# A change to a kernel

A Trainium2 kernel in raw Bass. Each change is traced through the code before it is run; then its result is given, and at the end why.

## The inputs

From the reference program:

~~~python
D_MODEL = 1024
BATCH = 1
SEQ = 512
DEPTH = 1
CHUNK = 64
MIX_WIDTH = D_MODEL
LRU_WIDTH = MIX_WIDTH // 2
ATT_WIDTH = MIX_WIDTH - LRU_WIDTH
LRU_BLOCKS = 8
LRU_BLOCK_W = LRU_WIDTH // LRU_BLOCKS
CONV_W = 4
LRU_C = 8.0
ATT_HEADS = 8
ATT_HEAD_DIM = ATT_WIDTH // ATT_HEADS
Q_BLOCK = 128
D_FF = -(-8 * D_MODEL // (3 * 256)) * 256
IN_COLS = 2 * LRU_WIDTH + 3 * ATT_WIDTH
EPS = 1e-6
CONV_WIDTH = D_MODEL // 2
CONV_GROUPS = 8
CONV_K = 3
ATTN_HEADS = 8
HEAD_DIM = 64
ATTN_WIDTH = ATTN_HEADS * HEAD_DIM
N_BRANCH = 2
FFN_HIDDEN = 2816
FFN_CONV_K = 3
IN_SPLITS = (CONV_WIDTH, CONV_WIDTH, CONV_WIDTH, ATTN_WIDTH, ATTN_WIDTH, ATTN_WIDTH, ATTN_HEADS, N_BRANCH * D_MODEL)
IN_WIDTH = sum(IN_SPLITS)
_drawn_inputs = setup_inputs
def setup_inputs(seed=0):
    out = dict(first_inputs(seed))
    for name, value in second_inputs(seed + 1).items():
        if name != "x":
            out[name + "_2"] = value
    return out
def setup_inputs(seed=0):
    import zlib
    import numpy as np
    out = dict(_drawn_inputs(seed))
    spreads = {}
    factors = {'b_rg': 8.0,
     'b_ig': 8.0,
     'norm_mix_g_2': 2.859,
     'b_gate_2': 8.0,
     'norm_ffn_g_2': 12.461,
     'norm_f_g_2': 7.704}
    for name, (base, spread) in spreads.items():
        noise = np.random.default_rng([zlib.crc32(name.encode()), seed]).standard_normal(out[name].shape)
        drawn = base * np.exp(spread * noise) if base else spread * noise
        out[name] = __import__('jax').numpy.asarray(drawn.astype(out[name].dtype))
    for name, factor in factors.items():
        out[name] = (out[name] * factor).astype(out[name].dtype)
    return out
~~~

## The kernel

This version passes the check below. Parts that the changes do not touch are left out, as marked.

~~~python
from contextlib import ExitStack
import concourse.bass as bass
from concourse import mybir
F32 = mybir.dt.float32
F32R = mybir.dt.float32r
BF16 = mybir.dt.bfloat16
ALU = mybir.AluOpType
ACT = mybir.ActivationFunctionType
P = 128
TOKENS = 512
D = 1024
DC = D // P
TB = TOKENS // P
WIDTH = 512
# ... lines 15 to 19 left out
EPS = 1e-6
# ... lines 21 to 26 left out
CAUSAL = sum(TOKENS - P * b for b in range(TB))
HALF = TOKENS // 2
KH = FC // 2
KEY_AT = [512, 128, 1024, 0]
QUERY_AT = [896, 1024, 512, 0]
# ... lines 32 to 45 left out
SLABS = []
HOME = []
def _add(w, kind, k0, nk, c0, nc_, home=None):
    SLABS.append((w, kind, k0, nk, c0, nc_))
    HOME.append(home or ("raw", sum(h[0] == "raw" for h in HOME), 0))
    return len(SLABS) - 1
def _cols_a(w, c0, n):
    first = len(SLABS)
    for j in range(n // COLS_A):
        _add(w, "A", 0, DC, c0 + j * COLS_A, COLS_A)
    return first
SUBS = [(0, 4), (4, 4), (8, 3)]
PRODUCTS = [("x", 0, (0, 0), (0, 0)),
            ("x", 1, (0, 1), (0, 1)),
            ("raw", 0, (1, 0), (1, 0)),
            ("x", 2, (1, 1), (0, 0)),
            ("y", 0, (1, 1), (1, 0)),
            ("y", 1, (0, 1), (0, 1)),
# ... lines 64 to 69 stand in the diff
    for place, stage, (kh, nh), _ in PRODUCTS:
        for j, (k0, nk) in enumerate(SUBS):
            _add(w, "B", kh * KH + k0, nk, nh * WIDTH, WIDTH, (place, j, stage) if place != "raw" else None)
    return first
S_LX = _cols_a("w_in", 0, WIDTH)
# ... lines 75 to 110 left out
S_DOWN = _seven("w_ffn_out")
# ... lines 112 to 125 left out
MIX_COLS = [WIDTH, 2 * WIDTH, 0, F_AT + HEADS, F_AT + HEADS + WIDTH, F_AT + HEADS + D, F_AT + HEADS + D + WIDTH]
# ... lines 127 to 142 left out
S_O2 = _cols_a("w_o_2", 0, D)
# ... lines 144 to 171 left out
S_DOWN2 = _seven("w_down_2")
N_SLABS = len(SLABS)
# ... lines 174 to 267 left out
def two_blocks(nc, t, out):
    with ExitStack() as ctx:
        def sb(name, shape, dt=F32, where=None):
            return (where or ctx).enter_context(nc.sbuf_tensor(name, shape, dt))
        def sem(name):
            return ctx.enter_context(nc.semaphore(name))
# ... lines 274 to 291 left out
        small = sb("small", [P, 64])
# ... lines 293 to 382 left out
        xnat = sb("xnat", [P, TB, D], F32, act_scope)
        act_scope.close()
        gain_out = nc.alloc_sbuf_tensor_at("gain_out", [P, D], F32, offset=x_base + 4 * 3 * WIDTH)
        junk = nc.alloc_sbuf_tensor_at("junk", [P, WIDTH], F32, offset=x_base + 4 * 3 * WIDTH + 4 * D)
        f_rows = nc.dram_tensor("f_rows", (HEADS, TOKENS), F32, kind="Internal").ap()
        psum = ctx.enter_context(nc.psum_tensor("psum", [P, 8, TOKENS], F32))
        x_in = [sem(f"x_in{b}") for b in range(TB)]
# ... lines 390 to 410 left out
        slab_done = sem("slab_done")
# ... lines 412 to 436 left out
        product_kept, rest_begun, half_done = sem("product_kept"), sem("rest_begun"), sem("half_done")
        xn_sq, xn_mean = sem("xn_sq"), sem("xn_mean")
# ... lines 439 to 443 left out
        f_stored, negf_in = sem("f_stored"), sem("negf_in")
        gate_pre, gate_ready = sem("gate_pre"), sem("gate_ready")
        s_done, s_max, p_exp, p_ready2, pt_done, pt_ready = sem("s_done"), sem("s_max"), sem("p_exp"), sem("p_ready2"), sem("pt_done"), sem("pt_ready")
        pv2_done = sem("pv2_done")
        up_scaled, up_tap, up_conv, up_silu = sem("up_scaled"), sem("up_tap"), sem("up_conv"), sem("up_silu")
# ... lines 449 to 455 stand in the diff
        def tap_col(tap, chunk):
            return par[:, bass.ds(chunk + (NROWS + tap * 2 * FC), 1)]
        z_sems = {"xz_in": xz_in, "xz_added": xz_added, "rz_in": rz_in, "yz_in": yz_in, "yz_added": yz_added, "second_in": second_in}
        def mix_chain(i):
            place = v2[:, 0:2] if i % 3 == 0 else v2[:, 2:4] if i % 3 == 1 else gc[:, 0:2] if i == 2 else rstd[:, 0:2]
# ... lines 461 to 469 left out
        def xg2_block(kh, th):
            return xg2[:, kh * WC:(kh + 1) * WC, th * HALF:(th + 1) * HALF]
        def home(s, n):
# ... lines 473 to 488 left out
            if s >= S_DOWN2 and (place, at) == ("y", 2):
                return y_last[:, 0:n]
            return (x_buf if place == "x" else y_buf)[at][:, 0:n]
        def landed(s, step=0):
# ... lines 493 to 498 left out
            second = s >= S_DOWN2
# ... lines 500 to 504 left out
        def quarter(n):
            kh, th = PRODUCTS[n // 3][3]
            k0, nk = SUBS[n % 3]
            return hid[:, kh * KH + k0:kh * KH + k0 + nk, th * HALF:(th + 1) * HALF]
        def xg_block(kh, th):
            return xg[:, kh * WC:(kh + 1) * WC, th * HALF:(th + 1) * HALF]
        def part_view(x, n):
            k0, nk = SUBS[n % 3]
            return x[:, k0 * HALF:(k0 + nk) * HALF].rearrange("p (k n) -> p k n", k=nk)
        def down_count(s):
            if S_DOWN <= s < S_K2:
                return s - S_DOWN + 1
            return s - S_DOWN2 + 1 + N_PARTS if s >= S_DOWN2 else 0
# ... lines 518 to 524 left out
        def act_block(x, kh, th):
            return x[:, kh * WC:(kh + 1) * WC, th * HALF:(th + 1) * HALF]
# ... lines 527 to 529 left out
        def hid_block(i, th):
            return hid[:, 2 * i:2 * i + 2, th * HALF:(th + 1) * HALF]
# ... lines 532 to 535 left out
        def _(sp):
            def load_slab(s, i=None):
                w, kind, k0, nk, c0, nc_ = SLABS[s]
# ... lines 539 to 544 left out
                dst = home(s, nk * nc_).rearrange("p (k n) -> p k n", k=nk)
                sp.dma_start(dst, src).then_inc(landed(s)[0], 16)
# ... lines 547 to 654 left out
            for s in range(S_DOWN2, N_SLABS):
# ... lines 656 to 658 left out
                if s == S_DOWN2:
                    sp.wait_ge(w_lo_ready, second_at("p6", LAST - 2) + 1)
                    sp.wait_ge(slab_done, second_at("p3", LAST - 1) + 1)
                if s == S_DOWN2 + 6:
                    sp.wait_ge(w_lo_ready, S_DOWN2)
                if s == S_DOWN2 + 12:
                    sp.wait_ge(slab_done, S_DOWN2)
                if s == S_DOWN2 + 14:
                    sp.wait_ge(xn_turned, 2)
# ... lines 668 to 678 stand in the diff
            g.memset(ident[:], 0.0).then_inc(ident_zeroed, 1)
            pool.wait_ge(ident_zeroed, 1)
            g.affine_select(out=ident[:], in_=ident[:], compare_op=ALU.not_equal, fill=1.0, base=0,
                            pattern=[[-1, P]], channel_multiplier=1).then_inc(ident_set, 1)
            g.memset(ones[:], 1.0).then_inc(const_set, 1)
            g.memset(eps[:, 0:1], EPS).then_inc(const_set, 1)
            g.memset(eps[:, 1:2], EPS * EPS).then_inc(const_set, 1)
# ... lines 686 to 701 left out
            def add_block(s):
                w, _, k0, nk, c0, nc_ = SLABS[s]
                place, at, stage = HOME[s]
                if stage:
                    used = (S_DOWN2 if s >= S_DOWN2 else S_DOWN) + 3 * [p[:2] for p in PRODUCTS].index((place, stage - 1)) + at
                    pool.wait_ge(w_lo_half, down_count(used))
                    pool.wait_ge(w_lo_ready, used + 1)
                    src = t[w][0].rearrange("(k p) n -> p k n", p=P)[:, k0:k0 + nk, c0:c0 + nc_]
                    g.dma_start(home(s, nk * nc_).rearrange("p (k n) -> p k n", k=nk), src,
                                accum_op=ALU.add).then_inc(landed(s)[0], 16)
            n = 0
            for rs in ((N_MIX,), (N_LRU,), (N_ATT,), (N_FFN,), (N_FINAL, N_MIX2)):
                if rs[0] == N_FINAL:
                    for kind, i in UP_ORDER:
                        if kind in NEXT_OF:
                            pool.wait_ge(w_lo_ready, up_at(kind, i) + 1)
                            s = up_at(NEXT_OF[kind], i)
                            w, _, k0, nk, c0, nc_ = SLABS[s]
                            src = t[w][0].rearrange("(k p) n -> p k n", p=P)[:, k0:k0 + nk, c0:c0 + nc_]
                            g.dma_start(home(s, nk * nc_).rearrange("p (k n) -> p k n", k=nk), src,
# ... lines 722 to 738 left out
                if rs[0] == N_FINAL:
                    for kind, i in MIX_ORDER:
                        if kind in NEXT_OF:
                            pool.wait_ge(w_lo_ready, mix_at(kind, i) + 1)
                            s = mix_at(NEXT_OF[kind], i)
                            w, _, k0, nk, c0, nc_ = SLABS[s]
                            src = t[w][0].rearrange("(k p) n -> p k n", p=P)[:, k0:k0 + nk, c0:c0 + nc_]
                            g.dma_start(home(s, nk * nc_).rearrange("p (k n) -> p k n", k=nk), src,
# ... lines 747 to 783 left out
            for kind, i in SECOND_UP_ORDER:
                if kind in NEXT_OF:
                    pool.wait_ge(w_lo_ready, second_at(kind, i) + 1)
                    s = second_at(NEXT_OF[kind], i)
                    w, _, k0, nk, c0, nc_ = SLABS[s]
# ... lines 789 to 794 left out
        def _(act):
# ... lines 796 to 809 left out
            def square(src, scale=1.0):
# ... lines 811 to 813 left out
                A(sq[:, n % 2], src, ACT.Square, scale=scale).then_inc(sq_ready, 1)
                state["sq"] += 1
            def split_act(q, hi, src, gain, free=None):
# ... lines 817 to 819 left out
                A(hi, src, ACT.Copy, scale=gain).then_inc(act_hi_ready, 1)
            def root(r, src):
                act.wait_ge(ssq_done, r + 1)
                A(rstd[:, RSTD_AT[r]], src, ACT.Sqrt, bias=eps[:, 0:1],
                  scale=1.0 / (WIDTH if r in (N_LRU, N_ATT) else D)).then_inc(root_done, 1)
# ... lines 825 to 837 left out
            A(small[:, 0:4], par[:, AT["lru_lambda"]:AT["lru_lambda"] + WC], ACT.Abs).then_inc(lam_abs, 1)
            act.wait_ge(lam_abs, 1)
            A(small[:, 4:8], small[:, 0:4], ACT.Exp, scale=-1.0).then_inc(lam_exp, 1)
            for s in range(0, S_V + 1):
# ... lines 842 to 848 left out
                if 2 <= s < 2 + WC:
# ... lines 850 to 854 left out
                    A(gate_t[:, c % 2], psum[:, b + 2], ACT.Sigmoid, bias=col("b_rg", c)).then_inc(act_step, 1)
                    A(gate_i[:, c % 2], psum[:, b + 3], ACT.Sigmoid, bias=col("b_ig", c)).then_inc(gate_read, 1)
# ... lines 857 to 859 left out
                    A(gate_t[:, c % 2], gate_t[:, c % 2], ACT.Tanh, scale=decay[:, c:c + 1]).then_inc(tanh_done, 1)
                    act.wait_ge(tanh_done, c + 1)
                    A(root_t[:, c % 2], gate_t[:, c % 2], ACT.Sqrt).then_inc(root_t_done, 1)
# ... lines 863 to 866 left out
            def log_part(h):
# ... lines 868 to 872 left out
                A(z, z, ACT.Exp, scale=-1.0).then_inc(act_step, 1)
                act.wait_ge(act_step, WC + h + 1)
                A(z, z, ACT.Ln, bias=1.0).then_inc(z_log, 1)
# ... lines 876 to 918 left out
            for c in range(DC):
                A(xg[:, c], xT[:, c], ACT.Copy, scale=col("norm_ffn", c)).then_inc(xg_ready, 1)
            act.wait_ge(rstd_ready, TURN[N_FFN] + 1)
            for th in range(2):
                for m in range(2):
                    A(rstd[:, 1 + th, m * HALF:(m + 1) * HALF], rstd[:, 0, th * HALF:(th + 1) * HALF], ACT.Copy).then_inc(r_doubled, 1)
# ... lines 925 to 927 left out
            def split_part(n, s_down=S_DOWN):
# ... lines 929 to 933 left out
                if made is not None:
                    act.wait_ge(sum_made, made + n % 3 + 1 + (12 if s_down == S_DOWN2 else 0))
# ... lines 936 to 1005 left out
            for c in range(DC):
                A(xg2[:, c], xT[:, c], ACT.Copy, scale=gain_both[:, c:c + 1]).then_inc(xg_ready, 1)
# ... lines 1008 to 1011 left out
            A(rstd[:, RSTD_AT[N_MIX2]], rstd[:, RSTD_AT[N_MIX2]], ACT.Sqrt, bias=eps[:, 1:2], scale=1.0 / D).then_inc(root_done, 1)
# ... lines 1013 to 1024 left out
            def sigmoids(i, nh):
                n = 2 * (i - FIRST_GATE) + 1 - nh
                act.wait_ge(gate_pre, n + 1)
                for j in range(2):
                    m = 2 * n + j
                    A((gc if m < DC else ga)[:, m % DC], mix_result(i, nh)[:, j], ACT.Sigmoid,
                      bias=col("b_gate_2", m)).then_inc(gate_ready, 1)
# ... lines 1032 to 1037 left out
            A(fsum[:, 1], fsum[:, 1], ACT.Exp, scale=-1.0).then_inc(f_exp, 1)
            act.wait_ge(f_exp, 1)
            A(fsum[:, 1], fsum[:, 1], ACT.Ln, bias=1.0).then_inc(f_ln, 1)
# ... lines 1041 to 1046 left out
            for e in range(S_MIX, S_V2):
# ... lines 1048 to 1052 left out
                if (kind, i) == ("p0", FIRST_GATE):
                    act.wait_ge(pair_made, 2)
                    for c in range(WC):
                        A(conv_u[:, c], conv_p[:, c], ACT.Copy, scale=col("conv_mix_w_2", 2 * WC + c)).then_inc(first_tap, 1)
# ... lines 1057 to 1066 left out
            def exps(h):
                for n, i in enumerate(QUERY_ORDER):
                    act.wait_ge(s_max, TB * h + n + 1)
                    part = probs[:, h % 2, QUERY_AT[i]:QUERY_AT[i] + P * (i + 1)]
                    k = 4 * (h % 2) + i
                    A(part, part, ACT.Exp, bias=small[:, 16 + k:17 + k], scale=-1.0, accum_out=small[:, 32 + k:33 + k]).then_inc(p_exp, 1)
# ... lines 1073 to 1075 left out
            for h in range(HEADS):
# ... lines 1077 to 1081 left out
                if h == 6:
                    act.wait_ge(s_max, 3 * TB)
# ... lines 1084 to 1108 left out
            def first_taps(i, side):
                own, to = (0, 2) if side == 0 else (4, 0)
                for j in range(2):
                    act.wait_ge(up_scaled, 4 * i + 2 * side + j + 1)
                    A(tmp[:, to + j], tmp[:, own + j], ACT.Copy, scale=tap_col(2, 2 * i + side * FC + j)).then_inc(up_tap, 1)
# ... lines 1114 to 1120 left out
            def quarter_hi(q):
                if q == 0:
                    act.wait_ge(xg_ready, 3 * DC)
                    act.wait_ge(half_done, 2)
# ... lines 1125 to 1128 left out
            def keep_second(kind, i):
# ... lines 1130 to 1138 left out
                if kind == "p2":
                    act.wait_ge(*((z_rest, n - 1) if i > SECOND_SEVEN else (sums_lo_ready, 12)))
                    A(ups(i)[:, :, 0:HALF], pair(psum[:, UP_BANK["p2"]]), ACT.Copy).then_inc(z_n0, 1)
            def gate_taps(i):
# ... lines 1143 to 1146 left out
                for j in range(2):
                    A(gate_conv[:, j], gates[:, j], ACT.Copy, scale=tap_col(2, 2 * i + j)).then_inc(up_tap, 1)
            def up_taps(i):
                act.wait_ge(z_n1, PAIRS + i - SECOND_SEVEN + 1)
                act.wait_ge(up_conv, 4 * i)
                for j in range(2):
                    A(hid[:, 2 * i + j], ups(i)[:, j], ACT.Copy, scale=tap_col(2, FC + 2 * i + j)).then_inc(up_tap, 1)
# ... lines 1154 to 1182 left out
            for e in range(S_UP + 2 * SECOND_SEVEN + 1, S_DOWN2):
# ... lines 1184 to 1192 left out
                if (kind, i) == ("up1", LAST):
                    act.wait_ge(slab_done, e + 1)
                    act.wait_ge(up_conv, 4 * (LAST - 1) + 2)
                    for j in range(2):
                        A(gates[:, j], psum[:, LAST_CONV_BANKS[j]], ACT.Copy, scale=tap_col(2, FC + 2 * LAST + j)).then_inc(last_scaled, 1)
# ... lines 1198 to 1209 left out
                if (kind, i) == ("gate1", LAST):
                    act.wait_ge(slab_done, e + 1)
                    for j in range(2):
                        A(hid[:, 2 * LAST + j], psum[:, LAST_GATE_BANKS[j]], ACT.Copy, scale=tap_col(2, 2 * LAST + j)).then_inc(last_scaled, 1)
# ... lines 1214 to 1217 left out
                if (kind, i) == ("p5", LAST - 1):
                    act.wait_ge(slab_done, e + 1)
                    act.wait_ge(up_hidden, 12)
                    for n in range(3):
                        split_part(n, S_DOWN2)
            nc.scalar.preload_act_table(ACT.Sqrt)
            def square_rows(u):
                b, half = UNITS[u]
                act.wait_ge(xn_sum, u + 1)
                if u:
# ... lines 1228 to 1233 stand in the diff
            def scale_row(b):
                half = b // 2
                act.wait_ge(xn_gained, b + 1)
                act.wait_ge(xn_inverse, b + 1)
                part = xnat[:, b, half * WIDTH:(half + 1) * WIDTH]
                A(part, part, ACT.Copy, scale=small[:, 52 + b:53 + b]).then_inc(xn_scaled, 1)
            for n in range(N_PARTS - 1):
                split_w(S_DOWN2 + n + 2)
                split_part(n + 3, S_DOWN2)
                if n in (2, 5):
                    act.wait_ge(up_hidden, 2 * LAST)
                    act.wait_ge(ffn_hidden, 2 * FFN_STEPS + 2)
                    act.wait_ge(slab_done, S_DOWN2 + n + 1)
                    keep_product(PRODUCT_BANK[n // 3], tmp[:, 2 * (n // 3):2 * (n // 3) + 2])
                if n in (1, 4):
                    k = (n - 1) // 3
                    act.wait_ge(xn_turned, k + 1)
                    A(xnat[:, 2 * k:2 * k + 2].rearrange("p b d -> p (b d)"),
                      psum[:, 0:4].rearrange("p b n -> p (b n)"), ACT.Copy).then_inc(xn_ready, 1)
                if n in (9, 15, 18):
                    for u in {9: (0, 1), 15: (2, 3), 18: (4, 5)}[n]:
                        square_rows(u)
                if n == 16:
                    row_root(0)
# ... lines 1258 to 1269 stand in the diff
            steps = {"n": 0, "evicted": 0, "mid": 4 * SECOND_SEVEN}
            def mark(ins):
                steps["n"] += 1
                ins.then_inc(dve_step, 1)
            def settle():
# ... lines 1275 to 1281 left out
            def split_w(s, i=None):
                if s >= N_SLABS:
# ... lines 1284 to 1301 left out
            def finished(s, i=None):
                dve.wait_ge(slab_done, s + 1 + (0 if i is None else 2 * i))
# ... lines 1304 to 1322 left out
            def decay_rate():
                dve.wait_ge(par_ready, 2)
                mark(V.tensor_tensor(gain_both[:, :], par[:, AT["norm_final"]:AT["norm_final"] + DC],
# ... lines 1326 to 1328 left out
                mark(V.tensor_scalar(small[:, 8:12], small[:, 4:8], 2.0, None, ALU.add))
                settle()
                mark(V.reciprocal(small[:, 8:12], small[:, 8:12]))
                settle()
                mark(V.tensor_tensor(small[:, 12:16], small[:, 8:12], small[:, 4:8], ALU.mult))
                settle()
                mark(V.tensor_tensor(small[:, 16:20], small[:, 12:16], small[:, 12:16], ALU.mult))
                settle()
                mark(V.tensor_scalar(small[:, 20:24], small[:, 16:20], 1.0 / 19, None, ALU.mult))
                for k in range(17, 1, -2):
                    settle()
                    mark(V.scalar_tensor_tensor(small[:, 20:24], small[:, 20:24], 1.0 / k, small[:, 16:20], ALU.add, ALU.mult))
                settle()
                mark(V.scalar_tensor_tensor(small[:, 20:24], small[:, 20:24], 1.0, small[:, 12:16], ALU.add, ALU.mult))
                mark(V.tensor_scalar(small[:, 24:28], lam, 0.0, -4.0, ALU.min, ALU.mult))
                settle()
                V.scalar_tensor_tensor(decay[:, :], small[:, 20:24], 8.0, small[:, 24:28], ALU.mult, ALU.add).then_inc(decay_ready, 1)
            def conv(c):
                mark(V.tensor_scalar(xc[:, c], lx[:, c], col("conv_w", 3 * WC + c), col("conv_b", c), ALU.mult, ALU.add))
                for d in range(1, 4):
# ... lines 1349 to 1351 left out
                    if d < 3:
                        mark(ins)
# ... lines 1354 to 1400 left out
            V.tensor_copy(small[:, 32:32 + TB], psum[:, 7, 0:TB]).then_inc(row_read, 1)
# ... lines 1402 to 1423 left out
            for b in (2, 3):
                V.tensor_scalar(v[:, b], bank(S_V + 1, b), small[:, 32 + b:33 + b], None, ALU.mult).then_inc(v_read, 1)
# ... lines 1426 to 1493 left out
            def split_part(n, second=0):
                if n >= N_PARTS:
                    return
                dve.wait_ge(part_hi_ready, n + 1 + N_PARTS * second)
# ... lines 1498 to 1602 left out
            def block_of(kh, th, j):
                k0, nk = SUBS[j]
                return hid[:, kh * KH + k0:kh * KH + k0 + nk, th * HALF:(th + 1) * HALF]
            def make_sum(n, second=0):
# ... lines 1607 to 1610 left out
                dst, one, two = ((k0b, k0b, k1b), (k0a, k0a, k0b), (k1a, k1a, k0a), (k0b, k1b, k0a))[n // 3]
                V.tensor_tensor(dst, one, two, ALU.subtract).then_inc(sum_made, 1)
# ... lines 1613 to 1619 left out
            for n in range(N_PARTS - 1):
# ... lines 1621 to 1637 left out
                if n == 17:
# ... lines 1639 to 1642 left out
                    for m in range(WC):
                        V.tensor_tensor(xT[:, WC + m, HALF:], xT[:, WC + m, HALF:], rest[:, m], ALU.add).then_inc(src_ready, 1)
# ... lines 1645 to 1650 left out
            for m in range(WC):
                pos = WC + m
                if m == 0:
                    dve.wait_ge(half_done, 1)
                if m == 2:
                    finished(S_K2 - 1)
                V.tensor_tensor(xT[:, m, HALF:], psum[:, PRODUCT_BANK[6] + m // 2, m % 2 * HALF:(m % 2 + 1) * HALF],
                                xT[:, m, HALF:], ALU.add).then_inc(src_ready, 1)
# ... lines 1659 to 1710 left out
            V.tensor_copy(small[:, 52:52 + TB], psum[:, bank_of(GROUP[S_K2]) + 3, 0:TB]).then_inc(row_read, 1)
# ... lines 1712 to 1731 left out
            def recombine_mix(kind, i):
# ... lines 1733 to 1741 left out
                if kind == "p2":
                    if i == 0:
                        dve.wait_ge(sums_lo_ready, 8)
                    V.tensor_tensor(b[:, :, 0:HALF], pair(psum[:, UP_BANK["p2"]]), row_factor(0), ALU.mult).then_inc(z_n0, 1)
                if kind == "p3":
# ... lines 1747 to 1751 left out
                    V.tensor_tensor(a[:, :, 0:HALF], pair(psum[:, UP_BANK["p4"]]), pair(rest), ALU.add).then_inc(z_m0, 1)
                    dve.wait_ge(z_m0, n)
                    scaled(a[:, :, 0:HALF], 0)
                if kind == "p5":
# ... lines 1756 to 1758 left out
                    V.tensor_tensor(a[:, :, HALF:], pair(rest), pair(k1), ALU.add).then_inc(z_m1, 1)
                    dve.wait_ge(z_m1, n)
                    scaled(a[:, :, HALF:], 1)
                if kind == "p6":
                    bank6 = OUT_BANKS[0] if i == MIXES - 1 else UP_BANK["p6"]
                    V.tensor_tensor(b[:, :, HALF:], pair(psum[:, bank6]), pair(rest), ALU.subtract).then_inc(z_n1, 1)
                    dve.wait_ge(z_n1, n)
                    scaled(b[:, :, HALF:], 1)
            def out_product(n):
                dve.wait_ge(gate_ready, 2 * (n + 1))
                for j in range(2):
                    ins = V.tensor_tensor(gc[:, 2 * n + j], psum[:, OUT_BANKS[j]], gc[:, 2 * n + j], ALU.mult)
                    ins.then_inc(early_read, 1) if j else mark(ins)
# ... lines 1772 to 1814 left out
            def largest(h):
# ... lines 1816 to 1820 left out
                for n, i in enumerate(QUERY_ORDER):
                    dve.wait_ge(s_done, 3 * h + (1, 2, 2, 3)[n])
                    w = P * (i + 1)
                    V.tensor_tensor_reduce(out=probs[:, h % 2, QUERY_AT[i]:QUERY_AT[i] + w],
                                           in0=head_columns(h)[:, QUERY_AT[i]:QUERY_AT[i] + w], in1=neg_f[:, h, 0:w],
                                           scale=-1.0, scalar=3.0e38, op0=ALU.add, op1=ALU.min,
                                           accum_out=small[:, at + i:at + i + 1]).then_inc(s_max, 1)
            def normalise(h):
                at = 32 + 4 * (h % 2)
                for n, i in enumerate(QUERY_ORDER):
                    dve.wait_ge(p_exp, TB * h + n + 1)
                    mark(V.reciprocal(small[:, at + 8 + i:at + 9 + i], small[:, at + i:at + i + 1]))
                    settle()
                    part = probs[:, h % 2, QUERY_AT[i]:QUERY_AT[i] + P * (i + 1)]
                    V.tensor_scalar(part, part, small[:, at + 8 + i:at + 9 + i], None, ALU.mult).then_inc(p_ready2, 1)
# ... lines 1836 to 1839 left out
            for b in (2, 3):
                V.tensor_scalar(v2[:, b], bank(S_V2 + 1, b), small[:, 52 + b:53 + b], None, ALU.mult).then_inc(v_read, 1)
# ... lines 1842 to 1948 left out
            def recombine_second(kind, i):
                n = PAIRS + i - SECOND_SEVEN + 1
                if kind == "p3":
# ... lines 1952 to 1957 left out
                    V.tensor_tensor(gates[:, :, 0:HALF], pair(psum[:, UP_BANK["p4"]]), pair(rest_2), ALU.add).then_inc(z_m0, 1)
                if kind == "p5":
# ... lines 1960 to 1962 left out
                    V.tensor_tensor(gates[:, :, HALF:], pair(rest_2), pair(kept_1), ALU.add).then_inc(z_m1, 1)
                if kind == "p6":
                    b = LAST_GATE_BANKS[0] if i == LAST - 1 else UP_BANK["p6"]
                    V.tensor_tensor(ups(i)[:, :, HALF:], pair(psum[:, b]), pair(rest_2), ALU.subtract).then_inc(z_n1, 1)
# ... lines 1967 to 2003 left out
            for e in range(S_UP + 2 * SECOND_SEVEN + 1, S_DOWN2):
                kind, i = SECOND_UP_ORDER[e - S_UP]
                finished(e)
# ... lines 2007 to 2039 left out
            split_w(S_DOWN2 + 2)
# ... lines 2041 to 2047 left out
            def rows_product(p):
                b = PRODUCT_BANK[p]
                return psum[:, b:b + 2]
            rest, p1, p5 = tmp[:, 4:6], tmp[:, 0:2], tmp[:, 2:4]
            xr = [[xnat[:, 2 * th:2 * th + 2, nh * WIDTH:(nh + 1) * WIDTH] for nh in range(2)] for th in range(2)]
            def gain_early(b):
                half, u = b // 2, (0, 1, 4, 5)[b]
                dve.wait_ge(xn_sq, u + 1)
# ... lines 2056 to 2068 stand in the diff
                                       ALU.mult, ALU.mult).then_inc(xn_out, 1)
            for n in range(N_PARTS - 1):
                if n < 12:
                    make_sum(n, 1)
                finished(S_DOWN2 + n)
                if n:
                    split_w(S_DOWN2 + n + 2)
                split_part(n + 3, 1)
                if n == 8:
                    dve.wait_ge(xn_ready, 1)
                    V.tensor_tensor(xr[0][0], rows_product(2), xr[0][0], ALU.add).then_inc(xn_sum, 2)
                if n == 11:
                    dve.wait_ge(product_kept, 4)
                    V.tensor_tensor(rest, rows_product(3), p1, ALU.subtract).then_inc(rest_begun, 1)
                    dve.wait_ge(rest_begun, 2)
                    dve.wait_ge(xn_ready, 2)
                    mark(V.tensor_tensor(xr[1][1], xr[1][1], p5, ALU.add))
                    settle()
                    mark(V.tensor_tensor(xr[0][1], xr[0][1], rest, ALU.add))
                    dve.wait_ge(gain_in, 16)
                    gain_early(0)
                    gain_early(1)
                if n == 14:
                    settle()
                    V.tensor_tensor(xr[0][1], rows_product(4), xr[0][1], ALU.add).then_inc(xn_sum, 2)
                if n == 16:
                    row_mean(0)
                    row_mean(1)
                if n == 17:
                    mark(V.tensor_tensor(rest, rows_product(5), rest, ALU.add))
                    settle()
# ... lines 2100 to 2122 stand in the diff
            sems = {"evicted": evicted, "lg_ready": lg_ready, "ffn_gate": ffn_gate, "ffn_up": ffn_up,
                    "gate_pre": gate_pre, "src_ready": src_ready, "up_scaled": up_scaled}
            def wait_freed(g, more=0):
                name, count = freed(g)
                pe.wait_ge(sems[name], count + more)
# ... lines 2128 to 2136 left out
            def product(dst, stationary, moving, first, last, after_one=None, after_two=None):
                ins = mm(dst, stationary[0], moving[0], start=first, stop=False)
                if after_one:
                    after_one(ins)
                ins = mm(dst, stationary[0], moving[1], start=False, stop=False)
                if after_two:
                    after_two(ins)
                return mm(dst, stationary[1], moving[0], start=False, stop=last)
            def w_part(s, k, c0, n):
                at = k * SLABS[s][5] + c0
                return w_at(w_hi, s, at, n), w_at(w_lo, s, at, n)
            def act_part(chunk, t0=0, n=TOKENS):
                return act_hi[:, chunk, t0:t0 + n], act_lo[:, chunk, t0:t0 + n]
            def slab_a(s, q=None, part=act_part, order=range(DC), ahead=lambda pos: None, bank=None, half=None):
                wait_w(s)
                b = bank_of(GROUP[s]) if bank is None else bank
                for pos, k in enumerate(order):
# ... lines 2154 to 2156 left out
                    for j in range(SLABS[s][5] // P):
                        ins = product(psum[:, b + j], w_part(s, k, j * P, P), part(k), pos == 0, pos == DC - 1)
# ... lines 2159 to 2161 left out
            def slab_b(s, part, q=None, order=(0, 1, 2, 3), ahead=lambda m: None):
# ... lines 2163 to 2167 left out
                for m in order:
                    ahead(m)
                    for k in range(WC):
                        ins = product(psum[:, b + m], w_part(s, k, m * P, P), part(k), k == 0, k == WC - 1)
                ins.then_inc(slab_done, 1)
            def slab_v(s, part, before=lambda k: None, first=range(TB), ahead=lambda tb: None):
                wait_w(s)
                if part == 0:
                    wait_banks(GROUP[s])
                b = bank_of(GROUP[s])
                for k in range(ROWS_B):
                    before(k)
                    for tb in first if k == 0 else range(TB):
                        if k == 0:
                            ahead(tb)
                        ins = product(psum[:, b + tb], act_part(ROWS_B * part + k, tb * P, P), w_part(s, k, 0, WIDTH),
                                      part == 0 and k == 0, part == 1 and k == ROWS_B - 1)
# ... lines 2185 to 2190 left out
            def turn_row(row, bank):
                for tb in range(TB):
# ... lines 2193 to 2200 left out
            for tb in range(TB):
                pe.wait_ge(x_in[tb], 16)
                for c in range(DC):
# ... lines 2204 to 2206 left out
                    if tb == TB - 1:
# ... lines 2208 to 2245 left out
            def scores_kq(h):
# ... lines 2247 to 2249 left out
                for kb in (1, 3, 0, 2):
# ... lines 2251 to 2253 left out
                    dst = columns(h, KEY_AT[kb], n)
# ... lines 2255 to 2258 left out
            def suffix(h):
                pairs = [(kb, jb) for kb in (0, 1, 3, 2) for jb in range(kb, TB)]
                def part(kb, jb, source, kind):
# ... lines 2262 to 2350 left out
            def seven_up(s, kind, bank, sums=(s_hi, s_lo)):
                for k in range(WC):
# ... lines 2353 to 2357 left out
                    for m in range(2):
                        dst = psum[:, bank, m * HALF:(m + 1) * HALF]
                        wh, wl = w_part(s, k, m * P, P)
# ... lines 2361 to 2421 left out
            def seven_product(n, k, m):
                at, k0 = PRODUCT_BANK[n // 3], SUBS[n % 3][0]
                dst = psum[:, at + m // 2, m % 2 * HALF:(m % 2 + 1) * HALF]
                fresh = n % 3 == 0 and n // 3 not in (2, 4) and k == 0 and m % 2 == 0
                hi, lo = (x[:, (k0 + k) * HALF:(k0 + k + 1) * HALF] for x in (part_hi, part_lo))
                wh, wl = w_part(S_DOWN + n, k, m * P, P)
# ... lines 2428 to 2433 left out
            for n in range(N_PARTS):
# ... lines 2435 to 2446 left out
                nk = SUBS[n % 3][1]
# ... lines 2448 to 2453 left out
                else:
                    wait_w(S_DOWN + n)
                    for m in range(4):
                        for k in range(nk):
                            ins = seven_product(n, k, m)
                        if m == 1:
                            ins.then_inc(half_done, 1)
# ... lines 2461 to 2522 left out
            def scores_qk(h):
# ... lines 2524 to 2527 left out
                for i in QUERY_ORDER:
# ... lines 2529 to 2531 left out
                    dst = columns(h, QUERY_AT[i], n)
                    mm(dst, queries[:, i * P:(i + 1) * P], k2[:, c, 0:n], start=i != 0, stop=False,
                       skip_group_check=True)
                    ins = mm(dst[:, i * P:n], ident_bf[:], mask_qk[:], start=False, stop=True, skip_group_check=True)
                    if i != 2:
                        ins.then_inc(s_done, 1)
            def turn_probs(h):
                pe.wait_ge(s_max, TB * (h + 1))
                for n, i in enumerate(QUERY_ORDER):
                    pe.wait_ge(p_ready2, TB * h + n + 1)
# ... lines 2542 to 2556 left out
            for tb in (2, 3, 0, 1):
# ... lines 2558 to 2560 left out
                for k in range(ROWS_B):
                    ins = product(psum[:, bank_of(GROUP[S_V2]) + tb], act_part(ROWS_B + k, tb * P, P), w_part(S_V2 + 1, k, 0, WIDTH),
# ... lines 2563 to 2567 left out
            def branch_part(m):
# ... lines 2569 to 2571 left out
                for k in range(WC - 1):
                    product(psum[:, bank_of(GROUP[S_OA2]) + m], w_part(S_OA2, k, m * P, P), act_part(WC + k), k == 0, False)
# ... lines 2574 to 2588 left out
            for m in (1, 2, 3, 0):
                for k in range(WC - 1 if m else 0, WC):
                    ins = product(psum[:, bank_of(GROUP[S_OA2]) + m], w_part(S_OA2, k, m * P, P), act_part(WC + k), k == 0, k == WC - 1)
            ins.then_inc(slab_done, 1)
            slab_b(S_OA2 + 1, lambda k: act_part(WC + k))
            for s in range(S_O2, S_UP):
# ... lines 2595 to 2597 left out
                    one_column(bank_of(GROUP[s]) + 2)
                slab_a(s, q=C_M2 if s == S_O2 else None, part=lambda k: (m_hi[:, k], m_lo[:, k]))
            def turn_x(k):
                for tb in range(2):
                    for c in range(DC):
# ... lines 2603 to 2614 stand in the diff
            assert bank_of(GROUP[S_DOWN2]) == bank_of(GROUP[S_DOWN]) == 4
            wait_banks(GROUP[S_UP])
            one_column(bank_of(GROUP[S_UP]) + 2)
            slab_a(S_UP, q=C_UP2, ahead=lambda pos: sum_squares(N_FFN2, bank_of(GROUP[S_UP]) + 3) if pos == DC - 2 else None)
            wait_banks(GROUP[S_UP + 1])
            slab_a(S_UP + 1)
            for s in range(S_UP + 2, S_UP + 2 * SECOND_SEVEN):
                wait_banks(GROUP[s])
                slab_a(s, half=half_done if s == S_UP + 2 * SECOND_SEVEN - 1 else None)
# ... lines 2624 to 2634 left out
            for n in range(N_PARTS):
                wait_half(S_DOWN2 + n)
                pe.wait_ge(part_lo_ready, n + 1 + N_PARTS)
# ... lines 2638 to 2644 left out
                    pe.wait_ge(product_kept, 4)
                if n == 18:
                    pe.wait_ge(rest_begun, 2)
                nk = SUBS[n % 3][1]
                if n < N_PARTS - 1:
# ... lines 2650 to 2663 stand in the diff
                    pe.wait_ge(z_rest2, PAIRS + SECOND_SEVENS)
                    pe.wait_ge(conv_done, WC + 4)
                    turn_x(0)
                if n == 4:
                    pe.wait_ge(xn_ready, 1)
# ... lines 2669 to 2673 left out
def kernel(**inputs):
# ... lines 2675 to 2683 left out
    out = nc.dram_tensor("out", (1, TOKENS, D), F32, kind="ExternalOutput").ap()
# ... lines 2685 to 2687 left out
~~~

## The check

Each version is built for the chip and then run in the instruction-level simulator with its race detector on. The run must end, and the outputs must be finite and agree with the reference within bounds. A version can fail by a data race, a semaphore race, a deadlock, NaN or inf, wrong values, a read of memory that it has not written, or a refusal by the build. The simulator fills memory that was never written with NaN and refuses most reads of bytes that still belong to an earlier tile.

## Change 1, to the kernel above

~~~diff
--- before.py
+++ after.py
@@ -64,6 +64,7 @@
             ("x", 3, (1, 0), (1, 1))]
 N_PARTS = len(PRODUCTS) * len(SUBS)
 PRODUCT_BANK = [4, 6, 4, 0, 6, 2, 0]
+LAST_BANK, LAST_PIECES = 4, [(0, 0, WIDTH), (1, 0, HALF), (1, HALF, HALF)]
 MIX2_ORDER = [4, 5, 6, 7, 0, 1, 2, 3]
 def _seven(w):
     first = len(SLABS)
@@ -449,7 +450,7 @@
         up_mid = sem("up_mid")
         up_hidden = sem("up_hidden")
         xn_gained, xn_scaled = sem("xn_gained"), sem("xn_scaled")
-        xn_inverse = sem("xn_inverse")
+        xn_inverse, xn_rest = sem("xn_inverse"), sem("xn_rest")
         xn_turned, xn_ready, xn_sum, xn_root, xn_out, stored = sem("xn_turned"), sem("xn_ready"), sem("xn_sum"), sem("xn_root"), sem("xn_out"), sem("stored")
         def col(name, j, n=P):
             return par[0:n, AT[name] + j:AT[name] + j + 1]
@@ -668,11 +669,15 @@
                 load_slab(s)
             sp.dma_start(gain_out[:, :], t["norm_f_g_2"].rearrange("(a d) -> a d", a=1).broadcast_to([P, D])).then_inc(gain_in, 16)
             out_rows = out[0].rearrange("(b p) d -> p b d", p=P)
-            for b in range(TB):
+            for b in range(TB - 1):
                 sp.wait_ge(xn_scaled, b + 1)
                 sp.wait_ge(xn_out, b + 1)
                 sp.dma_start(out_rows[:, b, :], xnat[:, b, :]).then_inc(stored, 16)
-            sp.wait_ge(stored, 16 * TB)
+            sp.wait_ge(xn_out, TB)
+            sp.dma_start(out_rows[:, TB - 1, 0:WIDTH], xnat[:, TB - 1, 0:WIDTH]).then_inc(stored, 16)
+            sp.wait_ge(xn_scaled, TB)
+            sp.dma_start(out_rows[:, TB - 1, WIDTH:], xnat[:, TB - 1, WIDTH:]).then_inc(stored, 16)
+            sp.wait_ge(stored, 16 * (TB + 1))
         @block.gpsimd
         def _(pool):
             g = nc.gpsimd
@@ -1228,6 +1233,16 @@
                     act.wait_ge(xn_sq, u)
                 A(junk[:, :], xnat[:, b, half * WIDTH:(half + 1) * WIDTH], ACT.Square,
                   accum_out=small[:, 8 + TB * half + b:9 + TB * half + b]).then_inc(xn_sq, 1)
+            def square_half(q):
+                act.wait_ge(xn_sum, 8 + q)
+                act.wait_ge(xn_sq, 7 + q)
+                A(junk[:, 0:HALF], xnat[:, TB - 1, q * HALF:(q + 1) * HALF], ACT.Square,
+                  accum_out=small[:, 56 + q:57 + q]).then_inc(xn_sq, 1)
+            def last_root(b):
+                act.wait_ge(xn_rest, b - 1)
+                act.wait_ge(xn_sq, 7 if b == 2 else 9)
+                A(small[:, 48 + b:49 + b], small[:, 10:11] if b == 2 else small[:, 57:58], ACT.Sqrt,
+                  bias=small[:, 56 + b:57 + b], scale=1.0 / D).then_inc(xn_root, 1)
             def row_root(b):
                 act.wait_ge(xn_mean, b + 1)
                 A(small[:, 48 + b:49 + b], small[:, 48 + b:49 + b], ACT.Sqrt, bias=eps[:, 0:1], scale=1.0 / D).then_inc(xn_root, 1)
@@ -1258,12 +1273,13 @@
                     row_root(1)
             scale_row(0)
             scale_row(1)
-            for n in range(3):
-                if n < 2:
-                    square_rows(6 + n)
-                if n >= 1:
-                    row_root(n + 1)
-                    scale_row(n + 1)
+            square_rows(6)
+            last_root(2)
+            square_half(0)
+            square_half(1)
+            last_root(3)
+            scale_row(2)
+            scale_row(3)
         @block.vector
         def _(dve):
             V = nc.vector
@@ -2056,13 +2072,14 @@
                 part = xnat[:, b, half * WIDTH:(half + 1) * WIDTH]
                 V.tensor_tensor(part, part, gain_out[:, half * WIDTH:(half + 1) * WIDTH], ALU.mult).then_inc(xn_gained, 1)
             def row_mean(b):
-                dve.wait_ge(xn_sq, (3, 4, 7, 8)[b])
+                dve.wait_ge(xn_sq, b + 3)
                 V.tensor_tensor(small[:, 48 + b:49 + b], small[:, 8 + b:9 + b], small[:, 8 + TB + b:9 + TB + b], ALU.add).then_inc(xn_mean, 1)
-            def row_out(b):
+            def row_inverse(b):
                 dve.wait_ge(xn_root, b + 1)
                 V.reciprocal(small[:, 52 + b:53 + b], small[:, 48 + b:49 + b]).then_inc(xn_inverse, 1)
+            def row_out(b):
                 dve.wait_ge(xn_inverse, b + 1)
-                dve.wait_ge(xn_sum, (3, 4, 7, 8)[b])
+                dve.wait_ge(xn_sum, (3, 4, 7, 9)[b])
                 half = 1 - b // 2
                 part = xnat[:, b, half * WIDTH:(half + 1) * WIDTH]
                 V.scalar_tensor_tensor(part, part, small[:, 52 + b:53 + b], gain_out[:, half * WIDTH:(half + 1) * WIDTH],
@@ -2100,23 +2117,31 @@
                     V.tensor_tensor(xr[1][1], xr[1][1], rest, ALU.add).then_inc(xn_sum, 2)
                     mark(V.tensor_tensor(xr[1][0], xr[1][0], rest, ALU.subtract))
                 if n == 18:
-                    row_out(0)
-                    row_out(1)
+                    for b in range(2):
+                        row_inverse(b)
+                        row_out(b)
                 if n == 19:
                     gain_early(2)
-                    gain_early(3)
+                    dve.wait_ge(xn_sq, 6)
+                    V.tensor_scalar(small[:, 58:59], small[:, 14:15], 1.0 / D, EPS, ALU.mult, ALU.add).then_inc(xn_rest, 1)
+                    mark(V.tensor_scalar(small[:, 59:60], small[:, 15:16], 1.0 / D, EPS, ALU.mult, ALU.add))
                     settle()
-            for n in range(3):
-                if n == 0:
-                    dve.wait_ge(half_done, 3)
-                if n == 1:
-                    finished(N_SLABS - 1)
-                if n < 2:
-                    part = xnat[:, 2 + n, 0:WIDTH]
-                    V.tensor_tensor(part, psum[:, PRODUCT_BANK[6] + n], part, ALU.add).then_inc(xn_sum, 1)
-                if n:
-                    row_mean(n + 1)
-                    row_out(n + 1)
+            def add_last(b, c0, n):
+                part = xnat[:, b, c0:c0 + n]
+                V.tensor_tensor(part, psum[:, LAST_BANK if c0 else PRODUCT_BANK[6] + b - 2, c0:c0 + n], part, ALU.add).then_inc(xn_sum, 1)
+            dve.wait_ge(half_done, 3)
+            add_last(2, 0, WIDTH)
+            gain_early(3)
+            dve.wait_ge(half_done, 4)
+            add_last(3, 0, HALF)
+            finished(N_SLABS - 1)
+            add_last(3, HALF, HALF)
+            row_inverse(2)
+            dve.wait_ge(xn_sq, 8)
+            V.scalar_tensor_tensor(small[:, 59:60], small[:, 56:57], 1.0 / D, small[:, 59:60], ALU.mult, ALU.add).then_inc(xn_rest, 1)
+            row_out(2)
+            row_inverse(3)
+            row_out(3)
         @block.tensor
         def _(pe):
             mm = nc.tensor.matmul
@@ -2603,12 +2628,12 @@
                         ins = nc.tensor.transpose(psum[:, 2 * tb + c // 4, (c % 4) * P:(c % 4 + 1) * P],
                                                   xT[:, c, (2 * k + tb) * P:(2 * k + tb + 1) * P], ident[:])
                 ins.then_inc(xn_turned, 1)
-            def rows_product(n, k, m):
-                dst = psum[:, PRODUCT_BANK[n // 3] + m]
+            def rows_product(n, k, m, c0=0, cols=WIDTH):
+                dst = psum[:, LAST_BANK if c0 else PRODUCT_BANK[n // 3] + m, c0:c0 + cols]
                 fresh = n % 3 == 0 and n // 3 not in (2, 4) and k == 0
                 at = (SUBS[n % 3][0] + k) * HALF + m * P
                 hi, lo = part_hi[:, at:at + P], part_lo[:, at:at + P]
-                wh, wl = w_part(S_DOWN2 + n, k, 0, WIDTH)
+                wh, wl = w_part(S_DOWN2 + n, k, c0, cols)
                 mm(dst, hi, wh, start=fresh, stop=False, skip_group_check=True)
                 mm(dst, hi, wl, start=False, stop=False, skip_group_check=True)
                 return mm(dst, lo, wh, start=False, stop=True, skip_group_check=True)
@@ -2650,14 +2675,14 @@
                     for k in range(nk):
                         if k == nk // 2:
                             wait_w(S_DOWN2 + n)
-                        for m in range(2):
-                            ins = rows_product(n, k, m)
+                        for m, c0, cols in LAST_PIECES if n >= N_PARTS - 3 else ((0, 0, WIDTH), (1, 0, WIDTH)):
+                            ins = rows_product(n, k, m, c0, cols)
                 else:
                     wait_w(S_DOWN2 + n)
-                    for m in range(2):
+                    for m, c0, cols in LAST_PIECES:
                         for k in range(nk):
-                            ins = rows_product(n, k, m)
-                        if m == 0:
+                            ins = rows_product(n, k, m, c0, cols)
+                        if not c0:
                             ins.then_inc(half_done, 1)
                 ins.then_inc(slab_done, 1)
                 if n == 1:
~~~

### Trace

1. Hunks, in order.
- Constants: LAST_BANK = 4; LAST_PIECES (0,0,512), (1,0,256), (1,256,256).
- New semaphore xn_rest.
- SP: block 3 is stored as two half DMAs; final wait stored ≥ 80.
- ACT: new square_half (junk, small 56–57, xn_sum 8/9, xn_sq) and last_root (small 50–51, bias small 58–59).
- ACT tail reordered; row_root(2), row_root(3) and square_rows(7) are gone.
- DVE: row_mean wait is b+3; row_inverse split from row_out; last xn_sum wait is 9.
- DVE tail: small 58, 59; add_last reads banks 0, 1, 4; gain_early(3) moved; half_done 3, 4.
- PE: rows_product takes c0, cols; n = 18, 19, 20 use LAST_PIECES; half_done rises twice at n = 20.

2. PE flags. N_PARTS = 21 and PRODUCT_BANK[6] = 0. At n = 18, k = 0, fresh is true for all three pieces: bank 0 columns 0:512, bank 1 columns 0:256, bank 4 columns 256:512. Does one start clear another open group? The Trainium skill, "PSUM — Partial Sum Buffer", states that a first matmul clears the written bits of its whole bank on the quadrants it writes, and that two open groups in one bank and quadrant cannot both start this way. The pieces sit in banks 0, 1 and 4, one group each. At n = 19 and 20 fresh is false and each piece adds onto its own columns. `w_part(S_DOWN2 + n, k, c0, cols)` gives at = k·512 + 256, 256 columns, matching dst. This closes.

3. Is bank 4 free at n = 18? Earlier users: product 0 (n = 0–2) and product 2 (n = 6–8), both PRODUCT_BANK 4. ACT reads banks 4–5 in keep_product at n = 2; DVE reads them at n == 8, `rows_product(2)`. PE at n == 18 runs `pe.wait_ge(rest_begun, 2)`. DVE raises rest_begun to 2 on completion of its n == 11 instruction, itself behind `product_kept ≥ 4`, which covers the ACT reads. The same PSUM page states that the VectorE queue is strict FIFO, so the n == 8 read was executed ahead of that instruction. Product 4 uses banks 6–7 and product 5 banks 2–3. Bank 4 has no reader left when the new write starts.

4. DVE reads against PE writes. The waits of 2 at quarter_hi and 3 in the old tail agree with half_done = 2 before n = 20. Piece 0 raises it to 3, piece 1 to 4, piece 2 (c0 = 256) raises only slab_done. One instruction carries one increment each. add_last(2,0,512) reads bank 0 after 3, while PE writes banks 1 and 4. add_last(3,0,256) reads bank 0+3−2 = 1 after 4, while PE writes bank 4. add_last(3,256,256) reads bank 4 columns 256:512 after finished(N_SLABS−1). No bank is shared in time, and only written columns are read.

5. xn_sum: 2 at n = 8, 4 at n = 14, 6 at n = 17, then 7, 8, 9 from add_last. square_rows(6) waits 7, square_half waits 8 and 9, row_out waits 7 and 9. UNITS is left out; gain_early's (0,1,4,5) and row_mean's columns place units 4, 5 at blocks 2, 3 upper half (small 14, 15) and unit 6 at block 2 lower half (small 10). xn_sq: 6 after unit 5, 7 after unit 6, 8 and 9 after the halves. square_half(q) waits xn_sq 7+q, ordering the junk rewrites. row_mean now runs only for b = 0, 1, where b+3 = 3, 4 as before.

6. small 58 and 59. At n == 19, `dve.wait_ge(xn_sq, 6)` precedes the reads of small 14 and 15. The printed earlier uses stop at column 55; small has 64 columns. Column 58 is written with xn_rest → 1; last_root(2) waits xn_rest 1 and xn_sq 7, reading small 10 and bias 58. Column 59 is written, marked and settled, then updated in place after `xn_sq ≥ 8` (covers small 56), xn_rest → 2. last_root(3) waits xn_rest 2 and xn_sq 9 (covers small 57). Every new column has a writer before its reader.

7. Arithmetic. Block 2: sqrt(s10/D + s14/D + EPS). Block 3: sqrt(s57/D + s56/D + s15/D + EPS). Both equal the old mean plus eps. The bias is a [128,1] fp32 SBUF column, like `eps[:, 0:1]` in row_root. The square of block 3's lower half is read before row_out(3) scales it: row_out(3) follows xn_root 4, which follows xn_sq 9. For block 2, xn_root 3 follows xn_sq 7.

8. gain_early(3) moved after add_last(2). It waits xn_sq 6 and scales xnat block 3 columns 512:1024, last written at n = 17 and squared by unit 5 under xn_sum 6. add_last(3) touches columns 0:512 only. xn_gained still counts 0, 1, 2, 3 in order, and scale_row(3) waits 4.

9. Deadlock? DVE: add_last ×3 needs PE only. row_inverse(2) needs xn_root 3; ACT gives it after square_rows(6) (xn_sum 7) and last_root(2) (xn_rest 1 from n == 19). DVE then waits xn_sq 8; ACT square_half(0) needs xn_sum 8, already given. xn_rest 2 follows; last_root(3) runs after square_half(1); row_inverse(3) gets xn_root 4. scale_row(2), scale_row(3) need xn_inverse 3, 4, issued without waiting on xn_scaled. The old xn_mean counts 3, 4 vanish with their waits. No cycle appears.

10. Stores. Blocks 0–2 keep both waits. Block 3 lower half is last written by row_out(3), half = 0, and its DMA waits xn_out 4. The upper half is last written by scale_row(3), and its DMA waits xn_scaled 4. ACT's scaling of the upper half may overlap the first DMA, but on disjoint bytes. The Trainium skill, "DMA: Bandwidth & Descriptors", warns that with DMAs sharing a semaphore a partial count proves nothing; the only wait is the full 5·16 = 80. xn_rest has a single incrementing engine and exact waits.

11. Same-engine neighbours. add_last(3) rewrites xr[1][0], marked at n = 17 and settled at n == 19. row_out reads small 52+b after xn_inverse. last_root writes small 50, 51, unread since the attention phase.

12. Weighing. No fault was followed to a failure. The riskiest new access is the PE write into bank 4 at n = 18, closed by `pe.wait_ge(rest_begun, 2)` behind the DVE read at n == 8; a race report there is the remaining possibility. The version is forecast to pass.

Verdict before the run: it passes the check (chance of passing: 80 in 100).

### Result

The version passed the check. It also gave the right result on a Trainium2 chip.

## Why change 1 passed

A near version failed with a data race:

~~~text
PsumBankConflict: PSUM bank conflict (core 0): DVE READ(psum) and the earlier PE WRITE(psum) both use PSUM bank 1, partitions 0-31, and nothing orders them: the earlier instruction is PE instruction #7626 and engine DVE is only synchronized with PE instructions through #7617.
Prior Instruction I-13802 :  PE Matmult out=[dt.float32@psum_set+768:[[4096, 128], [1, 256]]] in=[dt.float32r@w_hi_set+3328:[[4096, 128], [1, 256]], dt.float32r@part_lo_set+2688:[[2816, 128], [1, 128]]] start_tensor_calc=False stop_tensor_calc=True tile_size=(128, 128) tile_position=(0, 0)  update:S[slab_done]++1
[cut]
~~~

From that version to this one:

~~~diff
--- before.py
+++ after.py
@@ -65,4 +65,5 @@
 N_PARTS = len(PRODUCTS) * len(SUBS)
 PRODUCT_BANK = [4, 6, 4, 0, 6, 2, 0]
+LAST_BANK, LAST_PIECES = 4, [(0, 0, WIDTH), (1, 0, HALF), (1, HALF, HALF)]
 MIX2_ORDER = [4, 5, 6, 7, 0, 1, 2, 3]
 def _seven(w):
@@ -2128,5 +2129,5 @@
             def add_last(b, c0, n):
                 part = xnat[:, b, c0:c0 + n]
-                V.tensor_tensor(part, psum[:, PRODUCT_BANK[6] + b - 2, c0:c0 + n], part, ALU.add).then_inc(xn_sum, 1)
+                V.tensor_tensor(part, psum[:, LAST_BANK if c0 else PRODUCT_BANK[6] + b - 2, c0:c0 + n], part, ALU.add).then_inc(xn_sum, 1)
             dve.wait_ge(half_done, 3)
             add_last(2, 0, WIDTH)
@@ -2629,5 +2630,5 @@
                 ins.then_inc(xn_turned, 1)
             def rows_product(n, k, m, c0=0, cols=WIDTH):
-                dst = psum[:, PRODUCT_BANK[n // 3] + m, c0:c0 + cols]
+                dst = psum[:, LAST_BANK if c0 else PRODUCT_BANK[n // 3] + m, c0:c0 + cols]
                 fresh = n % 3 == 0 and n // 3 not in (2, 4) and k == 0
                 at = (SUBS[n % 3][0] + k) * HALF + m * P
@@ -2675,15 +2676,12 @@
                         if k == nk // 2:
                             wait_w(S_DOWN2 + n)
-                        for m in range(2):
-                            ins = rows_product(n, k, m)
+                        for m, c0, cols in LAST_PIECES if n >= N_PARTS - 3 else ((0, 0, WIDTH), (1, 0, WIDTH)):
+                            ins = rows_product(n, k, m, c0, cols)
                 else:
                     wait_w(S_DOWN2 + n)
-                    for k in range(nk):
-                        ins = rows_product(n, k, 0)
-                    ins.then_inc(half_done, 1)
-                    for c0 in (0, HALF):
+                    for m, c0, cols in LAST_PIECES:
                         for k in range(nk):
-                            ins = rows_product(n, k, 1, c0, HALF)
-                        if c0 == 0:
+                            ins = rows_product(n, k, m, c0, cols)
+                        if not c0:
                             ins.then_inc(half_done, 1)
                 ins.then_inc(slab_done, 1)
~~~

The weakest place is the split of block 3's lower half into two pieces of 256 columns. DVE runs `add_last(3, 0, HALF)` after `dve.wait_ge(half_done, 4)`, while PE still writes the second piece, which raises only slab_done. The Trainium skill, "PSUM — Partial Sum Buffer", gives the rule: two engines in one bank and quadrant at once collide, even on disjoint columns, so the guard goes by bank.

The line `psum[:, LAST_BANK if c0 else PRODUCT_BANK[n // 3] + m, c0:c0 + cols]` sends the second piece to bank 4, and `add_last` reads it there after `finished(N_SLABS - 1)`. Bank 4 is free, because `pe.wait_ge(rest_begun, 2)` at n == 18 follows the DVE read at n == 8.

The near version kept both pieces in bank 1. Its message names PE #7626, at psum_set+768 = 1·512 + 256, 256 columns, with `slab_done` attached. DVE was synchronized only through #7617, nine instructions earlier: three k steps of three matmuls, the point where half_done reaches 4. The DVE reader is cut from the message; in the printed code the only DVE read of bank 1 between `dve.wait_ge(half_done, 4)` and `finished(N_SLABS - 1)` is `add_last(3, 0, HALF)`.

`LAST_PIECES` opens the group in bank 4 with `fresh` at n = 18, k = 0, and n = 19 and 20 add onto it; no run of the move without this is shown.

The trace in hindsight. The forecast was right, and for the real cause. Step 4 decided it: the read of bank 1 falls while PE writes bank 4. Steps 2 and 3 closed the move into bank 4.

Step 6 speaks only of the printed uses of small, and these do stop at column 55; the `at` of `largest(h)` is left out, and the verdict did not depend on it.

Resting on left-out lines, among others: step 4 (half_done = 2 before n = 20), step 5 (UNITS), step 11 (small 50, 51 unread since attention). The pass settles these and step 12's doubt about bank 4.

To carry over. When a matmul output is split by columns so that VectorE can read one piece early, check which PSUM bank PE writes after the increment that the read waits on; disjoint columns of one bank still conflict. For a piece moved to a bank where earlier matmuls left the written bits set, give it its own start flag, as here, and a wait behind that bank's last reader.
